# A change to a kernel

A Trainium2 kernel in Tile. Each change is traced through the code before it is run; then its result is given, and at the end why.

## The inputs

From the reference program:

~~~python
D_MODEL = 1024
BATCH = 1
SEQ = 1024
DEPTH = 1
DEC_BATCH = 8
DEC_SEQ = 1
PAST_LEN = 1024
PAGE_SIZE = 128
N_MEM = 256
NSA_HEADS = 8
NSA_KV_HEADS = 2
NSA_GROUP = NSA_HEADS // NSA_KV_HEADS
HEAD_DIM = 64
CMP_BLOCK = 32
CMP_STRIDE = 16
SEL_BLOCK = 64
SEL_TOP = 16
WINDOW = 512
Q_BLOCK = 128
N_KV_SLOTS = 4
FORCE_BONUS = 1e4
GLA_HEADS = 4
GLA_DK = 64
GLA_DV = 128
GLA_GATE_RANK = 16
GLA_GATE_TAU = 16.0
GLA_CHUNK = 64
X_HEADS = 4
X_HEAD_DIM = 128
N_BUCKETS = 32
MAX_DISTANCE = 128
D_FF = 2816
CONV_W = 3
N_BRANCH = 3
EPS = 1e-6
NEG_INF = -1e30
TINY = 1e-30
NSA_QW = NSA_HEADS * HEAD_DIM
NSA_KVW = 6 * NSA_KV_HEADS * HEAD_DIM
NSA_GW = 3 * NSA_HEADS
GLA_KW = GLA_HEADS * GLA_DK
GLA_VW = GLA_HEADS * GLA_DV
X_W = X_HEADS * X_HEAD_DIM
IN_SIZES = (NSA_QW, NSA_KVW, NSA_GW, GLA_KW, GLA_KW, GLA_VW, GLA_GATE_RANK, GLA_VW, X_W, N_BRANCH * D_MODEL)
D_IN = sum(IN_SIZES)
kernel_name = 'nsa_gla_memory_hybrid_step'
~~~

## The kernel

This version passes the check below. Parts that the changes do not touch are left out, as marked.

~~~python
from contextlib import ExitStack
import numpy as np
import concourse.bass as bass
import concourse.tile as tile
from concourse import mybir
FT = mybir.dt.float32
FR = mybir.dt.float32r
I32 = mybir.dt.int32
AF = mybir.ActivationFunctionType
OP = mybir.AluOpType
AX = mybir.AxisListType
PSUM = bass.MemoryType.PSUM
DRAM = bass.MemoryType.DRAM
P = 128
D = 1024
S = 1024
NB = 8
# ... lines 18 to 23 stand in the diff
C_AT = (5, 6, 8, 9)
LAG = 4
T_X = (3, 4, 1)
T_XD = 2
T_GLA = 4
T_NK = 1
T_Q = 20
T_MIX = 1
N_MIX = 5
# ... lines 33 to 35 left out
FF = 2816
FT_N = FF // P
# ... lines 38 to 47 left out
def _onehot(rel, ok):
    rel = np.asarray(rel).reshape(-1)
    ok = np.broadcast_to(np.asarray(ok).reshape(-1), rel.shape)
# ... lines 51 to 53 left out
def _const_tables():
# ... lines 55 to 75 left out
    f["s4"] = (p[:, None] % 32 == np.arange(32)[None, :])
# ... lines 77 to 80 left out
    for k, a in f.items():
        off[k] = (cols, a.shape[1])
        cols += a.shape[1]
# ... lines 84 to 87 left out
    wi = 8 * c8 + j8
# ... lines 89 to 106 left out
def body(ctx, tc, A):
    nc = tc.nc
    V, SC, G, PE, SY = nc.vector, nc.scalar, nc.gpsimd, nc.tensor, nc.sync
# ... lines 110 to 112 left out
    wp = ctx.enter_context(pool("wp"))
    dp = ctx.enter_context(tc.tile_pool(name="dp", bufs=1, space=DRAM))
# ... lines 115 to 120 left out
    def bank_t():
        return pt.tile([P, 512], FT, name="bt")
    def bank_s():
        return ps.tile([P, 512], FT, name="bs")
    turns = [0]
    def bank_f():
        turns[0] ^= 1
        return (bank_d, bank_t)[turns[0]]()
    def bank_o():
        return po.tile([P, 512], FT, name="bo")
    cb = cp.tile([P, _BIG.shape[1]], FT, name="cb")
# ... lines 132 to 135 left out
    def tr(out, in_):
        k, m = in_.shape
        if m > 64:
            PE.transpose(out, in_, ident[:k, :k])
        else:
            PE.matmul(out, in_, ident[:k, :k], start=True, stop=True)
    def skew(n, *stages):
        for i in range(n + max(lag for lag, _ in stages)):
# ... lines 144 to 148 left out
    def copy(out, in_):
        flip[0] ^= 1
        if flip[0]:
            SC.activation(out, in_, AF.Copy)
        else:
            V.tensor_copy(out, in_)
    def pcopy(out, in_):
        G.tensor_scalar(out, in_, 1.0, 0.0, op0=OP.mult, op1=OP.add)
    def rstd_of(pl, ss, n, dim):
        v = pl.tile([P, n], FT, name=f"rv{n}", bufs=3)
        r = pl.tile([P, n], FT, name=f"rr{n}", bufs=3)
        k = ss.shape[0]
        V.tensor_scalar(v[:k], ss, 1.0 / dim, EPS, op0=OP.mult, op1=OP.add)
        G.tensor_tensor(r[:k], v[:k], C("mhalf")[:k, :n], op=OP.pow)
        return r
    def split(hi, lo, src, eng=V):
        SC.activation(hi, src, AF.Copy)
        eng.tensor_tensor(lo, src, hi.bitcast(FT), op=OP.subtract)
    def weights(kt, fill, eng=V):
        raw = wp.tile([P, 1024], FT, name="wraw", bufs=3)
        hi = wp.tile([P, 1024], FR, name="whi", bufs=2)
        lo = wp.tile([P, 1024], FR, name="wlo", bufs=2)
        fill(raw.rearrange("p (k m) -> p k m", m=P)[:, :kt])
        n = kt * P
        split(hi[:, :n], lo[:, :n], raw[:, :n], eng)
        return hi.rearrange("p (k m) -> p k m", m=P), lo.rearrange("p (k m) -> p k m", m=P)
    def mm3(out, w, ah, al, kt):
        n, last = 0, 3 * kt - 1
        for k in range(kt):
# ... lines 178 to 187 stand in the diff
            evac(c, cs, b[:, :c1 - c0])
    def dense_chunk(ws, evacs, c, ah, al):
        c0, c1 = CHS[c]
        for w, evac in zip(ws, evacs):
            b = bank_d()[:, :c1 - c0]
            mm3(b, w, lambda k: ah(k)[:, c0:c1], lambda k: al(k)[:, c0:c1], 8)
            evac(c, slice(c0, c1), b)
    def colfill(wap, c0):
        v = wap.rearrange("(k p) m -> p k m", p=P)
        return lambda raw: SY.dma_start(raw, v[:, :, c0:c0 + P])
    def bcast(pl, name, ap, n):
        t = pl.tile([P, n], FT, name=name)
        SY.dma_start(t, bass.AP(tensor=ap.tensor, offset=ap.offset, ap=[[0, P], [1, n]]))
        return t
    def norm_stat(pl, xt, k):
        xn = pl.tile([P, D], FT, name="nxn", bufs=3)
        ss = pl.tile([P, 1], FT, name="nss", bufs=3)
        SC.activation(xn[:k], xt[:k], AF.Square, accum_out=ss[:k])
        return xn, rstd_of(pl, ss[:k], 1, D)
    def norm_apply(xt, xn, r, k, gb):
        V.scalar_tensor_tensor(xn[:k], xt[:k], r[:k, 0:1], gb[:k], op0=OP.mult, op1=OP.mult)
    def norm_rows(pl, xt, k, gb):
        xn, r = norm_stat(pl, xt, k)
        norm_apply(xt, xn, r, k, gb)
        return xn
    def bank_m():
        segs[0] = (segs[0] + 1) % 2
        return (bank_t, bank_s)[segs[0]]()
    def norm_turn(xn, k, hi, lo, t0, bank=bank_t):
        for h in range(2):
            b = bank()
            bv = b[:, :4 * k].rearrange("p (a t) -> p a t", t=k)
            for a in range(4):
                tr(bv[:, a], xn[:k, (4 * h + a) * P:(4 * h + a + 1) * P])
            split(hi[:, 4 * h:4 * h + 4, t0:t0 + k], lo[:, 4 * h:4 * h + 4, t0:t0 + k], bv)
    def norm_block(pl, xt, k, gb, hi, lo, t0):
        norm_turn(norm_rows(pl, xt, k, gb), k, hi, lo, t0)
    def rstd_heads(pl, tag, src, k, n, d, bufs=2):
        sq = pl.tile([P, n * d], FT, name=f"sq{tag}", bufs=bufs)
        SC.activation(sq[:k], src, AF.Square)
        ss = pl.tile([P, n], FT, name=f"ss{tag}", bufs=2)
        V.tensor_reduce(ss[:k], sq[:k].rearrange("p (a d) -> p a d", d=d), axis=AX.X, op=OP.add)
# ... lines 230 to 240 left out
    d_win = dp.tile([S, 256], FT, name="d_win")
    d_q = dp.tile([S, 512], FT, name="d_q")
    d_dec = dp.tile([NB, 1280], FT, name="d_dec")
    d_lr = dp.tile([16, NT], FT, name="d_lr")
    d_z = dp.tile([16 * P, NT], FT, name="d_z")
    d_g = dp.tile([24 * P, NT], FT, name="d_g")
    d_o = [dp.tile([512, S], FT, name=f"d_o{i}") for i in range(3)]
    d_v = dp.tile([NB, 512], FT, name="d_v")
    d_x1 = dp.tile([NT, D], FT, name="d_x1")
# ... lines 250 to 265 left out
    def fill_steps():
        def raw_copy(scale=1.0):
# ... lines 268 to 272 left out
        row = 0
        for c0, n, fn in ((C_XQ, 4, raw_copy()), (C_GQ, 2, raw_copy(0.125)), (C_GK, 2, raw_copy()),
                          (C_GV, 4, raw_copy()), (C_R, 4, silu2)):
# ... lines 276 to 281 left out
        for n, (c0, dst, row, fn) in enumerate(jobs):
# ... lines 283 to 298 left out
        for _ in range(n):
# ... lines 300 to 305 left out
    with pool("xp") as xp, pool("bt", side="right") as bt_:
        xts = []
        def xload(i):
            xts.append(xp.tile([P, D], FT, name="xt", bufs=3))
# ... lines 310 to 351 left out
        SY.dma_start(gqb, bass.AP(tensor=A["g_nsa_q"].tensor, offset=0, ap=[[0, P], [1, 64]]))
        V.tensor_scalar(gqb, gqb, 0.125, None, op0=OP.mult)
        SY.dma_start(gkb, bass.AP(tensor=A["g_nsa_k"].tensor, offset=0, ap=[[0, P], [64, 3], [1, 64]]))
        SY.dma_start(bfar, bass.AP(tensor=A["rel_bias"].tensor, offset=31 * 8, ap=[[0, P], [1, 8]]))
# ... lines 356 to 358 left out
    def cmp_weights(pl):
        pn = pl.tile([32, P], FT, name="pen")
        for s, nm in enumerate("kv"):
            src = A[f"cmp_{nm}_w1"]
# ... lines 363 to 368 left out
        V.tensor_scalar(w2, w2, 0.5, None, op0=OP.mult)
# ... lines 370 to 385 left out
    def mem_kv():
        with pool("xa") as xa:
# ... lines 388 to 392 left out
            for i in range(2):
                xt = mkv[:, i]
# ... lines 395 to 398 left out
            for half in range(2):
                mb = [bank_s(), bank_s()]
                for kk in range(4):
                    raw = wp.tile([P, 1024], FT, name="wraw", bufs=3)
                    hi = wp.tile([P, 1024], FR, name="whi", bufs=2)
                    lo = wp.tile([P, 1024], FR, name="wlo", bufs=2)
# ... lines 405 to 423 left out
    for i in range(2, 6):
        fill, evac = kvjob(i)
# ... lines 426 to 432 left out
        def qfill(raw, g=g):
# ... lines 434 to 436 left out
        dense(8, qfill, hh, hl, lambda c, cs, b, g=g: SC.activation(qT[g][:, cs], b, AF.Copy))
# ... lines 438 to 447 left out
    def nat_turn(i):
        k = P if i < 8 else NB
        ts = slice(i * P, i * P + k)
        b1, b2, bq = bank_t(), bank_t(), bank_s()
        row = atx.tile([P, 768], FT, name="krow", bufs=4)
# ... lines 453 to 482 left out
    def nat_norm(i):
        k = P if i < 8 else NB
        ts = slice(i * P, i * P + k)
        row, qn, r, vs = nat.pop(i)
# ... lines 487 to 490 left out
        SY.dma_start(d_q[ts] if i < 8 else d_dec[:, 768:], qn[:k])
        if i < 8:
            SY.dma_start(o_rows[ts], row[:, :512])
            SY.dma_start(d_win[ts], row[:, 512:])
            if i >= 4:
                SY.dma_start(o_win[(i - 4) * P:(i - 3) * P], row[:, 512:])
        else:
            SY.dma_start(o_rows_s, row[:k, :512])
            SY.dma_start(o_win_s[:, 511], row[:k, 512:])
            SY.dma_start(d_dec[:, :768], row[:k])
    skew(9, (0, lambda n: nat_turn((n + 8) % 9)), (2, lambda n: nat_norm((n + 8) % 9)))
    actx.close()
    def compress(pl, X, k):
        hb = bank_s()
        hv = hb[:, :4 * k].rearrange("p (a c) -> p a c", c=k)
        xT = {}
        def turn(n):
            s, jh = divmod(n, 2)
            t = xT[n] = pl.tile([P, 4, 2, P], FT, name="xT", bufs=2)
            for kv in range(2):
                Xs = X(s, kv, jh)
                b = bank_t()
                bvw = b[:, :4 * k].rearrange("p (a c) -> p a c", c=k)
                for a in range(4):
                    tr(bvw[:, a], Xs[:k, a * P:(a + 1) * P])
                copy(t[:, :, kv, :k], bvw)
                tick(TK[3])
        def mult(n):
            s, jh = divmod(n, 2)
            for j in range(4):
                PE.matmul(hv[:, 2 * s:2 * s + 2], w1[:, s, 4 * jh + j].rearrange("p r e -> p (r e)"), xT[n][:, j, :, :k],
                          start=jh == 0 and j == 0, stop=jh == 1 and j == 3)
        skew(4, (0, turn), (1, mult))
        up = pl.tile([64, 4, P], FT, name="cup", bufs=1)
        hid = pl.tile([64, 4, P], FT, name="chid", bufs=1)
        SC.activation(up[:, :, :k], hv[64:128], AF.Copy)
        V.memset(hid[:, :, k - 1:k], 0.0)
        V.tensor_tensor(hid[:, :, :k - 1], hv[0:64, :, :k - 1], up[:, :, 1:k], op=OP.add)
        for s in range(2):
            V.tensor_scalar(hid[:, 2 * s:2 * s + 2, :k], hid[:, 2 * s:2 * s + 2, :k], pec[:, s:s + 1], None, op0=OP.add)
        hx, ux = hid[:, :, :k], up[:, :, :k]
        SC.activation(ux, hx, AF.Square)
        V.tensor_scalar(ux, ux, 0.044715, 1.0, op0=OP.mult, op1=OP.add)
        V.tensor_tensor(ux, ux, hx, op=OP.mult)
        SC.activation(ux, ux, AF.Tanh, scale=0.7978845608028654)
        V.scalar_tensor_tensor(hx, ux, 1.0, hx, op0=OP.add, op1=OP.mult)
        tick(TK[4])
        ob = bank_s()
        for s in range(2):
            for kv in range(2):
                o = (2 * s + kv) * 64
                PE.matmul(ob[:k, o:o + 64], hid[:, 2 * s + kv, :k], w2[:, s], start=True, stop=True)
# ... lines 543 to 547 left out
                                   gkb[:k, 0], op0=OP.mult, op1=OP.mult)
        return kc, ob[:k, 128:256]
    def gate_in(m0, br, m):
        tg = m0.tile([P, NT], FT, name="tg", bufs=2)
        SY.dma_start(tg, d_g[(br * 8 + m) * P:(br * 8 + m + 1) * P])
        return tg
    def branch_in(m0, br, ot):
        for h in range(4):
# ... lines 556 to 562 stand in the diff
        vc2 = n0.tile([P, 2, 128], FT, name="vc2")
        kT = n0.tile([P, 2, S], FR, name="kT")
        kW = n0.tile([P, 2, 8, 192], FR, name="kW")
        vS = n0.tile([P, 2, 8, 128], FT, name="vS")
        nb_ = n0.tile([P, 8, 256], FT, name="nb_")
        cbi = n0.tile([P, 8, 120], FT, name="cbi")
        ebi = n0.tile([P, 8, 128], FT, name="ebi")
        with pool("nk", side="right") as nk_:
            for i in range(8):
# ... lines 572 to 574 left out
                ks = nk_.tile([P, 4, 2, 64], FR, name="ks", bufs=2)
                split(ks[:, :, 0], ks[:, :, 1], kn.rearrange("p a (k d) -> p (a k) d", d=64))
                tick(TK[6])
                b = bank_t()
                for a in range(4):
                    tr(b[:, a * P:(a + 1) * P], ks[:, a].rearrange("p x d -> p (x d)").bitcast(FT))
# ... lines 581 to 590 left out
            for h in range(8):
                V.tensor_scalar(ebi[:, h], C("edge"), bfar[:, h:h + 1], None, op0=OP.add)
            def mkX(s, kv, jh):
                X = nk_.tile([64, 512], FT, name="Xp", bufs=4)
                SY.dma_start(X.rearrange("c (j d) -> c j d", d=64), o_rows.rearrange("(c j) f -> c j f", j=16)[
                    :, 8 * jh:8 * jh + 8, s * 128 + kv * 64:s * 128 + kv * 64 + 64])
                return X
            kc, vps = compress(nk_, mkX, 64)
            V.memset(vc2, 0.0)
            SC.activation(vc2[:64, 0], vps, AF.Copy)
            V.tensor_copy(vc2[64:128, 1], vps)
            kcs = nk_.tile([64, 2, 2, 64], FR, name="kcs")
            split(kcs[:, :, 0], kcs[:, :, 1], kc[:64].rearrange("p (a d) -> p a d", d=64))
            tick(TK[7])
            b = bank_t()
            for kv in range(2):
                tr(b[:, kv * 64:kv * 64 + 64], kcs[:, kv].rearrange("p a d -> p (a d)").bitcast(FT))
            for kv in range(2):
                copy(kW[:, kv, :, :64], b[:, None, kv * 64:kv * 64 + 64].to_broadcast([P, 8, 64]))
        groups = [(qb, gp) for qb in QB for gp in range(2)]
        npl = nctx.enter_context(pool("np", side="right"))
        rings = [npl.ring(21 * 1024, name="pring")] * 2
        qt = nsa_q(npl, *groups[0])
        tick(TK[8])
        late = []
        for n, (qb, gp) in enumerate(groups):
# ... lines 617 to 621 left out
                nql = nctx.enter_context(pool("nq", side="right"))
                rings = [nql.ring(35 * 1024, name="qring"), rings[0]]
            env = (npl, rings, kT, kW, vS, vc2, nb_, cbi, ebi)
            st = dict(qb=qb, gp=gp, qt=qt)
            fore = list(nsa_scores(st, *env))
            if n + 1 < len(groups):
                fore.insert(len(fore) // 2, lambda n=n: st.update(nxt=nsa_q(npl, *groups[n + 1])))
            back = late[:-LAG] if LAG and n > 1 else late
# ... lines 630 to 635 stand in the diff
            for j, step in enumerate(fore):
                step()
                if n < N_MIX:
                    tick(TK[9])
                while done < len(back) * (j + 1) // len(fore):
                    back[done]()
                    done += 1
            qt = st.get("nxt")
# ... lines 644 to 647 left out
        return mctx, m0, ot, tgs
    def nsa_q(npl, qb, gp, bufs=2):
# ... lines 650 to 653 left out
        qt = npl.tile([P, 2, 4, P], FR, name="qt", bufs=bufs)
        b = bank_t()
        for i in range(4):
            tr(b[:, i * P:(i + 1) * P], qn[:, i].rearrange("p u d -> p (u d)"))
        split(qt[:, 0], qt[:, 1], b.rearrange("p (i t) -> p i t", t=P))
        return qt
    def nsa_scores(st, npl, rings, kT, kW, vS, vc2, nb_, cbi, ebi):
# ... lines 661 to 666 left out
        st["S"] = [None] * 4
        st["W"] = [None] * 4
# ... lines 669 to 675 left out
        def cols(a, b):
            return lambda bank: bank[:, a:b]
        def pair(bank):
            return bank[:, :384].rearrange("p (x c) -> p x c", c=192)
        def segment(i, kaps, ops, cnt):
            segs[0] = (segs[0] + 1) % 5
            bank = (bank_s, bank_d)[segs[0] % 2]()
            for o, kap in kaps:
                for x in range(2):
                    PE.matmul(o(bank), qt[:, x, i], kap, start=x == 0, stop=x == 1)
            for br, o, dst, bias in ops:
                c = cnt[br]
                V.tensor_tensor_reduce(out=dst, in0=o(bank), in1=bias, scale=-1.0,
                                       scalar=3e38 if c[0] == 0 else pp[:, i, c[2] + c[0] - 1:c[2] + c[0]],
                                       op0=OP.add, op1=OP.min,
# ... lines 691 to 693 left out
        def expo(i, br, t):
            SC.activation(t, t, AF.Exp, bias=nm[:, i, br:br + 1], scale=-1.0, accum_out=sm[:, i, br:br + 1])
        def rescale(i, br, t):
            G.tensor_scalar(t, t, rs[:, i, br:br + 1], gv[:, i // 2, i % 2, br:br + 1], op0=OP.mult, op1=OP.mult)
        T = nk * P
        cut = [0, T] if T <= 512 else [0, min(512, T - 256), T]
        u0 = (7 - qb) * 8
        for i in range(4):
# ... lines 702 to 706 left out
            def sel(c0, c1, i=i, kv=kv, cnt=cnt, far=far, nbh=nbh):
                if c0 == 0:
                    st["S"][i] = rings[0].tile([P, T], FT, name="s_s")
# ... lines 710 to 732 left out
                t = st["W"][i] = rings[1].tile([P, nw * P], FT, name="s_w")
# ... lines 734 to 767 left out
    def nsa_blocks(st, npl, rings, kT, kW, vS, vc2, nb_, cbi, ebi):
# ... lines 769 to 790 left out
        def mult(n):
# ... lines 792 to 806 left out
            ot = npl.tile([P, 256], FT, name="ot", bufs=2)
# ... lines 808 to 816 left out
    def nsa_decode(dn):
# ... lines 818 to 831 left out
        SY.dma_start(bias, bass.AP(tensor=d_dbias.tensor, offset=d_dbias.offset, ap=[[0, 4], [SW, 8], [1, SW]]))
# ... lines 833 to 851 left out
        for t in range(4):
# ... lines 853 to 863 left out
            def mkX(s, kv, jh, Gt=Gt):
                X = dn.tile([P, 512], FT, name="Xd", bufs=2)
# ... lines 866 to 941 left out
            s3 = Sd[:, :1024].rearrange("p (j c) -> p j c", c=64)
# ... lines 943 to 1001 left out
    def xatt():
        with pool("xk", side="right") as xk:
# ... lines 1004 to 1022 left out
            with pool("xb", side="right") as xa:
# ... lines 1024 to 1055 left out
                def score(n):
                    i, hf = divmod(n, 2)
# ... lines 1058 to 1070 left out
                    for x in range(2):
                        h = 2 * hf + x
                        SC.activation(pr[:, x], b[:, x * 256:(x + 1) * 256], AF.Exp, bias=nm[:, x:x + 1],
                                      scale=xr[:, h * 8 + i:h * 8 + i + 1], accum_out=sm[:, x:x + 1])
# ... lines 1075 to 1078 left out
                def turn(n):
                    tb = bank_t()
# ... lines 1081 to 1085 left out
                def mult(n):
                    i, hf = divmod(n, 2)
# ... lines 1088 to 1094 left out
                    if hf:
                        ot = xa.tile([P, 512], FT, name="xot", bufs=2)
# ... lines 1097 to 1100 left out
            with pool("xd", side="right") as xd:
# ... lines 1102 to 1108 left out
                def turn(b):
# ... lines 1110 to 1113 left out
                    for m in range(2):
                        tb = bank_t()
# ... lines 1116 to 1134 left out
                for m in range(2):
                    tb = bank_t()
# ... lines 1137 to 1149 left out
                tb = bank_t()
                tr(tb[:, :P], on)
                V.tensor_copy(odec[:, 2], tb[:, :P].rearrange("p (h c) -> p h c", c=32)[:, :, :NB])
    def gla():
        with pool("gp", side="right") as gpl:
# ... lines 1155 to 1247 left out
            def pair(c):
                ab = bank_s()
                kt_ = gpl.tile([P, 2, P], FT, name="kt_", bufs=2)
                tb = bank_t()
# ... lines 1252 to 1287 left out
            def turn(c):
                on = mid[c]
                tb = bank_t()
                for h in range(4):
                    tr(tb[:, h * P:(h + 1) * P], on[:, h * P:(h + 1) * P])
                of = gpl.tile([P, 4, P], FT, name="gof", bufs=1)
                V.scalar_tensor_tensor(of, tb.rearrange("p (h t) -> p h t", t=P), go, rT[:, :, c * P:(c + 1) * P],
                                       op0=OP.mult, op1=OP.mult)
                SY.dma_start(d_o[1].rearrange("(h p) t -> p h t", p=P)[:, :, c * P:(c + 1) * P], of)
# ... lines 1297 to 1299 left out
        with pool("gdl", side="right") as gdl:
# ... lines 1301 to 1304 left out
            SY.dma_start(rd, d_z[12 * P:16 * P].rearrange("(h p) t -> p h t", p=P)[:, :, S:])
# ... lines 1306 to 1312 left out
            for b in range(NB):
                for a in range(2):
                    for h2 in range(2):
                        hs = slice(h2 * 64, h2 * 64 + 64)
# ... lines 1317 to 1319 left out
            for b in range(NB):
# ... lines 1321 to 1325 left out
                for a in range(2):
                    V.tensor_scalar(sd[:, b, a], sd[:, b, a], ed[:, a, b:b + 1], None, op0=OP.mult)
                    V.scalar_tensor_tensor(sd[:, b, a], vb[:, a], gsm[:, 4 + a, b:b + 1], sd[:, b, a],
                                           op0=OP.mult, op1=OP.add)
# ... lines 1330 to 1332 left out
                    PE.matmul(ob[r0:r0 + 32, :P], qz[:, a, b], sd[:, b, a], start=b < 4 and a == 0,
# ... lines 1334 to 1340 left out
            tb = bank_t()
            tr(tb[:, :P], on)
            for h in range(4):
                src = tb[:, :P].rearrange("p (m x h) -> p x m h", m=4, h=4)[:, 0:2, :, h]
                V.scalar_tensor_tensor(odec[:, 1, h].rearrange("p (x m) -> p x m", x=2), src, go,
# ... lines 1346 to 1350 left out
    m0ctx, m0, ot, tgs = nsa()
    mctx = ExitStack()
    fq = ctx.enter_context(pool("fq", side="right"))
    wk = mctx.enter_context(pool("wk", side="right"))
    w_o = A["w_o"].rearrange("(k p) m -> k p m", p=P)
    owt = []
    def w_out(pl):
        k = len(owt)
        raw = wp.tile([P, 1024], FT, name="wraw", bufs=3)
# ... lines 1360 to 1374 stand in the diff
                if n == 2 and m in (3, 5):
                    w_out(wk)
                tg = tgs.pop(0) if tgs else gate_in(m0, br, m)
                def wfill(raw, m=m, br=br, wname=wname):
                    if br:
                        SY.dma_start(raw, A[wname].rearrange("(k p) m -> p k m", p=P)[:, :, m * P:(m + 1) * P])
                    else:
                        v = A[wname].rearrange("(k g d) m -> k d g m", k=2, d=64)
                        for kv in range(2):
                            SY.dma_start(raw[kv * 64:kv * 64 + 64], v[kv, :, :, m * P:(m + 1) * P])
                def mevac(c, cs, b, m=m, n=n, tg=tg):
                    if n == 0:
                        V.scalar_tensor_tensor(acc[:, m, cs], tg[:, cs], 1.0, b, op0=OP.add, op1=OP.mult)
                        return
                    tmp = mo.tile([P, CW], FT, name="mtmp", bufs=2)[:, :b.shape[-1]]
                    V.scalar_tensor_tensor(tmp, tg[:, cs], 1.0, b, op0=OP.add, op1=OP.mult)
                    if n == 1:
# ... lines 1392 to 1402 stand in the diff
            w_out(wo)
        gffn = bcast(wo, "gffn", A["g_ffn"], D)
        cwt = fq.tile([P, 4, FT_N], FT, name="cwt")
        gl = [fq.tile([P, 10, n], FT, name=f"gl{n}") for n in (12, 10)]
        scT = fq.tile([P, FT_N, 16], FT, name="scT")
        cwn = fs.tile([4 * FT_N, P], FT, name="cwn")
        SY.dma_start(cwn[:3 * FT_N], A["conv_w"].rearrange("w (f p) -> (w f) p", p=P))
        SY.dma_start(cwn[3 * FT_N:], A["conv_b"].rearrange("(f p) -> f p", p=P))
# ... lines 1411 to 1421 stand in the diff
            SY.dma_start(xt[:k], xsrc[i] if i < 8 else xdec)
            for hf in range(2):
                cs = slice(hf * 512, (hf + 1) * 512)
                b = bank_s()
                if i == 8:
                    for j in range(8):
                        for w_ in range(2):
                            PE.matmul(b[:40], mst[:, j], owt[j][w_][:, cs], start=j + w_ == 0, stop=j + w_ == 8)
# ... lines 1430 to 1438 stand in the diff
                    norm_turn(*prev)
            if i == 2:
                b = bank_t()
                tr(b[:, :4 * FT_N], cwn)
                V.tensor_copy(cwt.rearrange("p w f -> p (w f)"), b[:, :4 * FT_N])
                b = bank_t()
                for f in range(FT_N):
# ... lines 1446 to 1452 stand in the diff
    fp = ctx.enter_context(pool("fp"))
# ... lines 1454 to 1561 stand in the diff
        "g_x_k", "w_nsa_out", "w_gla_out", "w_x_out", "w_o", "g_ffn", "w_up", "conv_w", "conv_b", "w_down"]
_OUTS = [("y_p", (1, 1024, 1024)), ("y_s", (8, 1, 1024)), ("rows_p", (1, 1024, 4, 2, 64)),
         ("win_p", (1, 512, 2, 2, 64)), ("gla_p", (1, 4, 64, 128)), ("conv_p", (1, 2, 2816)),
         ("mem_kv_p", (1, 256, 2, 4, 128)), ("rows_s", (8, 1, 4, 2, 64)), ("win_s", (8, 512, 2, 2, 64)),
         ("gla_s", (8, 4, 64, 128)), ("conv_s", (8, 2, 2816))]
def build(inputs):
    import concourse.bacc as bacc
    nc = bacc.Bacc("TRN2", target_bir_lowering=False, num_devices=1)
    arrays = {n: np.ascontiguousarray(inputs[n]) for n in _INS}
    arrays["big"], arrays["oh"] = _BIG, _OH
    A = {}
    for n, a in arrays.items():
        A[n] = nc.dram_tensor(f"in_{n}", a.shape, mybir.dt.from_np(a.dtype), kind="ExternalInput").ap()
    for n, shape in _OUTS:
        A[n] = nc.dram_tensor(f"out_{n}", shape, FT, kind="ExternalOutput").ap()
# ... lines 1577 to 1580 left out
def kernel(**inputs):
# ... lines 1582 to 1584 left out
    return tuple(r.results[0][f"out_{n}"] for n, _ in _OUTS)
~~~

## The check

Each version is built for the chip and then run in the instruction-level simulator with its race detector on. The run must end, and the outputs must be finite and agree with the reference within bounds. A version can fail by a data race, a semaphore race, a deadlock, NaN or inf, wrong values, a read of memory that it has not written, or a refusal by the build. The simulator fills memory that was never written with NaN and refuses most reads of bytes that still belong to an earlier tile. Tile gives a tile its slot at its first write; tiles of one tag take their slots in the order in which the code first writes them, while other ready work may be reordered; a deadlock over slots is found when the kernel is built. The race detector takes semaphore waits and drains, with what follows from them, as order. Queue order serves between TensorE's matmuls and transposes, except in the row-tile case below; on another engine it does not order a compute instruction's write after an earlier compute instruction's read, whatever the distance. It also counts as data races, when nothing orders them, two engines on one PSUM bank and 32-partition quadrant, reads included; two matmuls from different row tiles of one tiling mode into one bank and quadrant; and two Pool instructions in which different Q7 cores both read or both write the same 16 partitions, the cores being counted from each operand's start partition. A wait on an engine's compute instruction covers its earlier compute instructions. Most reads of SBUF or PSUM bytes last written under another tensor's name are refused, padding included.

## Change 1, to the kernel above

~~~diff
--- before.py
+++ after.py
@@ -18,6 +18,8 @@
 NT = S + NB
 CHS = ((0, 384), (384, 768), (768, NT))
 CW = 384
+HW = 520
+QUARTERS = ((0, 256), (256, 512), (512, 772), (772, NT))
 QB = (0, 1, 2, 3, 7, 6, 5, 4)
 BT = (0, 0, 0, 0, 0, 0, 2, 2, 4, 6, 7, 8)
 W_AT = (2, 3)
@@ -178,10 +180,9 @@
             for a, b in ((w[0], ah), (w[0], al), (w[1], ah)):
                 PE.matmul(out, a[:, k], b(k), start=n == 0, stop=n == last)
                 n += 1
-    def dense(kt, fill, ah, al, evac, chunks=(0, 1, 2), bank=None):
+    def dense(kt, fill, ah, al, evac, chs=CHS, bank=None):
         w = weights(kt, fill)
-        for c in chunks:
-            c0, c1 = CHS[c]
+        for c, (c0, c1) in enumerate(chs):
             b = (bank or bank_d)()
             cs = slice(c0, c1)
             mm3(b[:, :c1 - c0], w, lambda k: ah(k)[:, cs], lambda k: al(k)[:, cs], kt)
@@ -556,7 +557,7 @@
             of = m0.tile([P, NT], FT, name="of", bufs=2)
             SY.dma_start(of[:, :S], d_o[br][h * P:(h + 1) * P])
             V.tensor_copy(of[:, S:], odec[:, br, h])
-            split(ot[:, h], ot[:, 4 + h], of)
+            split(ot[0][:, h], ot[1][:, h], of)
     def nsa():
         nctx = ExitStack()
         n0 = nctx.enter_context(pool("n0", side="right"))
@@ -630,6 +631,7 @@
             rest = late[len(back):]
             if n == len(groups) - 2:
                 ot = m0.tile([P, 8, NT], FR, name="oo")
+                ot = ot[:, :4], ot[:, 4:]
                 branch_in(m0, 2, ot)
                 tgs = [gate_in(m0, 2, m) for m in range(2)]
             done = 0
@@ -1360,15 +1362,18 @@
         SY.dma_start(raw, w_o[k])
         owt.append((pl.tile([P, D], FR, name=f"oh{k}"), pl.tile([P, D], FR, name=f"ol{k}")))
         split(*owt[k], raw)
+    def fq_tile(name, dt=FR):
+        return fq.tile([P, 8 * HW], dt, name=name)
     with pool("mo") as mo:
         acc = mo.tile([P, 8, NT], FT, name="acc")
         for n, (br, wname) in enumerate(((2, "w_x_out"), (1, "w_gla_out"), (0, "w_nsa_out"))):
             if n == 1:
-                ot = fq.tile([P, 8, NT], FR, name="m_lo")
+                ot = [fq_tile(f"ml{x}")[:, :4 * NT].rearrange("p (k t) -> p k t", t=NT) for x in range(2)]
             elif n == 2:
                 ot = m0.tile([P, 8, NT], FR, name="oo")
-                m_hi = fq.tile([P, 8, NT], FR, name="m_hi")
-                m_lo = fq.tile([P, 8, NT], FR, name="m_lo")
+                ot = ot[:, :4], ot[:, 4:]
+                mh, ml = [[fq_tile(f"{a}{x}").rearrange("p (k t) -> p k t", t=HW) for x in range(2)]
+                          for a in ("mh", "ml")]
             if n:
                 branch_in(m0, br, ot)
             for m in range(8):
@@ -1392,11 +1397,12 @@
                         G.tensor_tensor(acc[:, m, cs], acc[:, m, cs], tmp, op=OP.add)
                         return
                     V.tensor_tensor(tmp, acc[:, m, cs], tmp, op=OP.add)
-                    SC.activation(m_hi[:, m, cs], tmp, AF.Copy, scale=0.5)
-                    V.scalar_tensor_tensor(m_lo[:, m, cs], tmp, 0.5, m_hi[:, m, cs].bitcast(FT),
+                    x, ls = c // 2, slice(cs.start - c // 2 * 512, cs.stop - c // 2 * 512)
+                    SC.activation(mh[x][:, m, ls], tmp, AF.Copy, scale=0.5)
+                    V.scalar_tensor_tensor(ml[x][:, m, ls], tmp, 0.5, mh[x][:, m, ls].bitcast(FT),
                                            op0=OP.mult, op1=OP.subtract)
-                dense(4, wfill, lambda k: ot[:, k], lambda k: ot[:, 4 + k], mevac, bank=bank_f)
-    f_hi, f_lo = m_hi, m_lo
+                dense(4, wfill, lambda k: ot[0][:, k], lambda k: ot[1][:, k], mevac,
+                      chs=QUARTERS if n == 2 else CHS, bank=bank_f)
     m0ctx.close()
     with pool("fs", side="right") as fs, pool("wo") as wo:
         while len(owt) < 8:
@@ -1411,11 +1417,13 @@
         scn = fs.tile([16, FF], FT, name="scn")
         SY.dma_start(scn, A["state_conv"].rearrange("b t f -> (b t) f"))
         prev = None
+        carry = fq.tile([P, FT_N, 2], FT, name="carry")
+        V.memset(carry, 0.0)
         mst = wo.tile([P, 8, 40], FR, name="mst")
         V.memset(mst.bitcast(FT), 0.0)
-        V.tensor_copy(mst[:, :, 0:8], m_hi[:, :, S:])
-        V.tensor_copy(mst[:, :, 32:40], m_lo[:, :, S:])
-        for i in range(9):
+        V.tensor_copy(mst[:, :, 0:8], mh[1][:, :, 512:])
+        V.tensor_copy(mst[:, :, 32:40], ml[1][:, :, 512:])
+        for i in (0, 1, 2, 3, 8, 4, 5, 6, 7):
             k = P if i < 8 else NB
             ts = slice(i * P, i * P + k)
             xt = wo.tile([P, D], FT, name="x2", bufs=3)
@@ -1430,9 +1438,10 @@
                     V.tensor_tensor(xt[:k, cs], xt[:k, cs], b[32:40], op=OP.add)
                 else:
                     n = 0
+                    x, ls = i // 4, slice(i % 4 * P, i % 4 * P + P)
                     for j in range(8):
-                        for a_, w_ in ((m_hi, 0), (m_lo, 0), (m_hi, 1)):
-                            PE.matmul(b[:k], a_[:, j, ts], owt[j][w_][:, cs], start=n == 0, stop=n == 23)
+                        for a_, w_ in ((mh, 0), (ml, 0), (mh, 1)):
+                            PE.matmul(b[:k], a_[x][:, j, ls], owt[j][w_][:, cs], start=n == 0, stop=n == 23)
                             n += 1
                 V.tensor_tensor(xt[:k, cs], xt[:k, cs], b[:k], op=OP.add)
                 if hf == 0 and prev:
@@ -1446,7 +1455,8 @@
                     tr(b[:, f * 16:(f + 1) * 16], scn[:, f * P:(f + 1) * P])
                 V.tensor_copy(scT.rearrange("p f t -> p (f t)"), b[:, :FT_N * 16])
             SY.dma_start(d_x1[ts], xt[:k])
-            prev = norm_rows(wo, xt, k, gffn), k, f_hi, f_lo, i * P
+            x = min(i // 4, 1)
+            prev = norm_rows(wo, xt, k, gffn), k, mh[x], ml[x], i * P - 512 * x
         norm_turn(*prev)
     mctx.close()
     SY.dma_start(A["conv_s"][:, 0], A["state_conv"][:, 1])
@@ -1454,108 +1464,228 @@
     sizes = (3, 3, 3, 3, 3, 3, 2, 2)
     groups = [list(range(sum(sizes[:g]), sum(sizes[:g + 1]))) for g in range(len(sizes))]
     assert groups[-1][-1] == FT_N - 1
-    yacc = fp.tile([P, 8, NT], FT, name="yacc")
-    GW = 2 + S + 24
-    fh = lambda k: f_hi[:, k]
-    fl = lambda k: f_lo[:, k]
-    ups = {}
-    def devac(gi, m, c, cs, b):
+    QN = HW // 2
+    GW = 2 + HW + 24
+    tops = fp.tile([P, 8, 4 * QN], FR, name="tops")
+    def blocks(ph, q):
+        return [[[t[ph][:, 4 * r:4 * r + 4, c * q:(c + 1) * q] for t in (mh, ml)] for c in range(2)] for r in range(2)]
+    def t_view(i, q):
+        return [tops[:, 2 * i + x].rearrange("p (k t) -> p k t", t=QN)[:, :, :q] for x in range(2)]
+    def form(ph, q, tmp):
+        v = tmp.rearrange("p (a k t) -> p a k t", k=4, t=QN)
+        ta, tb, tc_, td = [v[:, a, :, :q] for a in range(4)]
+        (b11, b12), (b21, b22) = [[[x.bitcast(FT) for x in b] for b in row] for row in blocks(ph, q)]
+        V.tensor_tensor(td, b12[0], b12[1], op=OP.add)
+        G.tensor_tensor(tc_, b22[0], b22[1], op=OP.add)
+        V.tensor_tensor(ta, td, b11[0], op=OP.subtract)
+        V.tensor_tensor(ta, ta, b11[1], op=OP.subtract)
+        V.tensor_tensor(tb, tc_, ta, op=OP.subtract)
+        split(*t_view(1, q), tb)
+        G.tensor_tensor(td, tc_, td, op=OP.subtract)
+        split(*t_view(2, q), td)
+        split(*t_view(0, q), ta)
+        V.tensor_tensor(tc_, b21[0], tb, op=OP.subtract)
+        G.tensor_tensor(tc_, tc_, b21[1], op=OP.add)
+        split(*t_view(3, q), tc_)
+    turn3 = [0]
+    def w_half(src, eng=V):
+        turn3[0] = (turn3[0] + 1) % 3
+        if turn3[0]:
+            t = wp.tile([P, 1024], FR, name=("whi", "wlo")[turn3[0] - 1], bufs=2)
+        else:
+            t = fp.tile([P, 1024], FR, name="whl", bufs=2)
+        hi, lo = t[:, :512], t[:, 512:]
+        split(hi, lo, src, eng)
+        return hi.rearrange("p (k m) -> p k m", m=P), lo.rearrange("p (k m) -> p k m", m=P)
+    def plain(ph, q, raw, gx_, dv, us, n1):
+        for r, g in ((raw[1], 1), (raw[0], 0)):
+            hi = wp.tile([P, 1024], FR, name="whi", bufs=2)
+            lo = wp.tile([P, 1024], FR, name="wlo", bufs=2)
+            split(hi, lo, r)
+            w = [x.rearrange("p (k m) -> p k m", m=P) for x in (hi, lo)]
+            for c in range(2):
+                b = bank_f()[:, :q]
+                cs = slice(c * q, (c + 1) * q)
+                mm3(b, w, lambda k: mh[ph][:, k, cs], lambda k: ml[ph][:, k, cs], 8)
+                if not g:
+                    SC.activation(us[:, c], b, AF.Copy)
+                elif c == 0:
+                    SC.activation(gx_[:, 2:2 + q], b, AF.Copy)
+                else:
+                    SC.activation(gx_[:, 2 + q:2 + q + n1], b[:, :n1], AF.Copy)
+                    if ph:
+                        V.tensor_copy(dv[:, :, 2], b[:, n1:])
+    def strassen(ph, q, raw, gx_, dv, us, n1):
+        (b11, b12), (b21, b22) = blocks(ph, q)
+        t1, t2, t3, t4 = [t_view(i, q) for i in range(4)]
+        p1, u2, u4 = [fp.tile([P, QN], FT, name=n)[:, :q] for n in ("p1", "u2", "u4")]
+        X, W, Z = [bank_f() for _ in range(3)]
+        (a11, a12), (a21, a22) = [(r[:, :512], r[:, 512:]) for r in raw]
+        s1, s2, s3, s4 = [fp.tile([P, 512], FT, name="sw", bufs=4) for _ in range(4)]
+        G.tensor_tensor(s1, a21, a22, op=OP.add)
+        G.tensor_tensor(s2, s1, a11, op=OP.subtract)
+        G.tensor_tensor(s3, a11, a21, op=OP.subtract)
+        G.tensor_tensor(s4, a12, s2, op=OP.subtract)
+        def product(bank, src, b, start, stop, eng=V):
+            w = w_half(src, eng)
+            n = 0
+            for k in range(4):
+                for wi, x in ((0, 0), (0, 1), (1, 0)):
+                    PE.matmul(bank[:, :q], w[wi][:, k], b[x][:, k], start=start and n == 0, stop=stop and n == 11,
+                              skip_group_check=not start)
+                    n += 1
+        product(X, a11, b11, True, True)
+        SC.activation(p1, X[:, :q], AF.Copy)
+        product(W, s2, t2, True, True)
+        V.tensor_tensor(u2, W[:, :q], p1, op=OP.add)
+        product(Z, s3, t3, True, True)
+        product(W, s1, t1, False, True)
+        V.tensor_tensor(u4, W[:, :q], p1, op=OP.add)
+        V.tensor_tensor(gx_[:, 2 + q:2 + q + n1], Z[:, :n1], u4[:, :n1], op=OP.add)
+        if ph:
+            V.tensor_tensor(dv[:, :, 2], Z[:, n1:q], u4[:, n1:], op=OP.add)
+        product(X, a12, b21, False, True)
+        SC.activation(us[:, 0], X[:, :q], AF.Copy)
+        product(Z, a22, t4, False, True)
+        V.tensor_tensor(gx_[:, 2:2 + q], Z[:, :q], u2, op=OP.add)
+        product(W, s4, b22, False, True)
+        V.tensor_tensor(us[:, 1], W[:, :q], p1, op=OP.add)
+    def up(ph, f):
+        q = QH[ph]
+        raw = []
+        for c0 in (f * P, FF + f * P):
+            raw.append(wp.tile([P, 1024], FT, name="wraw", bufs=3))
+            colfill(A["w_up"], c0)(raw[-1].rearrange("p (k m) -> p k m", m=P))
+        gx_ = fp.tile([P, GW], FT, name="gx_", bufs=1)
+        us_ = fp.tile([P, HW], FT, name="us", bufs=1)[:, :2 * q]
+        us = us_.rearrange("p (c t) -> p c t", t=q)
+        ng = 2 * q - (NB if ph else 0)
+        dv = gx_[:, 2 + ng:2 + ng + 24].rearrange("p (b x) -> p b x", x=3)
+        V.tensor_copy(gx_[:, 0:2], carry[:, f])
+        if ph:
+            V.tensor_copy(dv[:, :, 0:2], scT[:, f].rearrange("p (b t) -> p b t", t=2))
+        n1 = ng - q
+        if f == 0:
+            plain(ph, q, raw, gx_, dv, us, n1)
+        else:
+            strassen(ph, q, raw, gx_, dv, us, n1)
+        n = ng + (24 if ph else 0)
+        if ph:
+            V.tensor_copy(gl[f // 12][:, 0:2, f % 12], gx_[:, ng:ng + 2])
+            V.tensor_copy(gl[f // 12][:, 2:10, f % 12], dv[:, :, 2])
+            n -= 2
+        else:
+            V.tensor_copy(carry[:, f], gx_[:, ng:ng + 2])
+        cv = fp.tile([P, GW], FT, name="cv", bufs=1)
+        G.tensor_scalar(cv[:, :n], gx_[:, :n], cwt[:, 0, f:f + 1], cwt[:, 3, f:f + 1], op0=OP.mult, op1=OP.add)
+        V.scalar_tensor_tensor(cv[:, :n], gx_[:, 1:n + 1], cwt[:, 1, f:f + 1], cv[:, :n], op0=OP.mult, op1=OP.add)
+        V.scalar_tensor_tensor(cv[:, :n], gx_[:, 2:n + 2], cwt[:, 2, f:f + 1], cv[:, :n], op0=OP.mult, op1=OP.add)
+        SC.activation(cv[:, :n], cv[:, :n], AF.Gelu_apprx_tanh)
+        a_hi = fp.tile([P, 2 * QN], FR, name="a_hi", bufs=5)[:, :2 * q]
+        a_lo = fp.tile([P, 2 * QN], FR, name="a_lo", bufs=5)[:, :2 * q]
+        G.tensor_tensor(us_[:, :ng], cv[:, :ng], us_[:, :ng], op=OP.mult)
+        if ph:
+            cvd = cv[:, 2 + ng:2 + ng + 24].rearrange("p (b x) -> p b x", x=3)[:, :, 0]
+            G.tensor_tensor(us_[:, ng:], cvd, us_[:, ng:], op=OP.mult)
+        split(a_hi, a_lo, us_)
+        return a_hi, a_lo
+    def w_dn(gi):
+        return A["w_down"].rearrange("(f p) m -> p f m", p=P)[:, groups[gi][0]:groups[gi][-1] + 1]
+    def down(gi, ats, yacc, q):
+        n = len(ats) * P
+        for m in range(8):
+            raw = fp.tile([P, 384], FT, name="draw", bufs=2)
+            hi = fp.tile([P, 384], FR, name="dhi", bufs=2)
+            lo = fp.tile([P, 384], FR, name="dlo", bufs=2)
+            SY.dma_start(raw[:, :n].rearrange("p (k m) -> p k m", m=P), w_dn(gi)[:, :, m * P:(m + 1) * P])
+            split(hi[:, :n], lo[:, :n], raw[:, :n])
+            w = [x.rearrange("p (k m) -> p k m", m=P) for x in (hi, lo)]
+            for c in range(2):
+                cs = slice(c * q, (c + 1) * q)
+                b = bank_s()[:, :q]
+                mm3(b, w, lambda k: ats[k][0][:, cs], lambda k: ats[k][1][:, cs], len(ats))
+                devac(gi, yacc, m, cs, b)
+    def devac(gi, yacc, m, cs, b):
         if gi == 0:
             SC.activation(yacc[:, m, cs], b, AF.Copy)
         else:
             V.tensor_tensor(yacc[:, m, cs], yacc[:, m, cs], b, op=OP.add)
-    def w_dn(gi):
-        return A["w_down"].rearrange("(f p) m -> p f m", p=P)[:, groups[gi][0]:groups[gi][-1] + 1]
-    def down(gi):
-        ats = ups.pop(gi)
-        for m in range(8):
-            dense(len(ats), lambda raw: SY.dma_start(raw, w_dn(gi)[:, :, m * P:(m + 1) * P]),
-                  lambda k: ats[k][0], lambda k: ats[k][1],
-                  lambda c, cs, b: devac(gi, m, c, cs, b), bank=bank_s)
-    for gi, grp in enumerate(groups):
-        ats = ups[gi] = []
-        for f in grp:
-            gx_ = fp.tile([P, GW], FT, name="gx_", bufs=2)
-            V.memset(gx_[:, 0:2], 0.0)
-            dv = gx_[:, 2 + S:].rearrange("p (b x) -> p b x", x=3)
-            V.tensor_copy(dv[:, :, 0:2], scT[:, f].rearrange("p (b t) -> p b t", t=2))
-            def gevac(c, cs, b, gx_=gx_, dv=dv):
-                n = b.shape[-1] - (NB if c == 2 else 0)
-                SC.activation(gx_[:, 2 + cs.start:2 + cs.start + n], b[:, :n], AF.Copy)
-                if c == 2:
-                    V.tensor_copy(dv[:, :, 2], b[:, n:])
-            dense(8, colfill(A["w_up"], FF + f * P), fh, fl, gevac, bank=bank_f)
-            V.tensor_copy(gl[f // 12][:, 0:2, f % 12], gx_[:, S:S + 2])
-            V.tensor_copy(gl[f // 12][:, 2:10, f % 12], dv[:, :, 2])
-            cv = fp.tile([P, GW], FT, name="cv", bufs=2)
-            n = GW - 2
-            G.tensor_scalar(cv[:, :n], gx_[:, :n], cwt[:, 0, f:f + 1], cwt[:, 3, f:f + 1], op0=OP.mult, op1=OP.add)
-            V.scalar_tensor_tensor(cv[:, :n], gx_[:, 1:n + 1], cwt[:, 1, f:f + 1], cv[:, :n], op0=OP.mult, op1=OP.add)
-            V.scalar_tensor_tensor(cv[:, :n], gx_[:, 2:n + 2], cwt[:, 2, f:f + 1], cv[:, :n], op0=OP.mult, op1=OP.add)
-            SC.activation(cv[:, :n], cv[:, :n], AF.Gelu_apprx_tanh)
-            a_hi = fp.tile([P, NT], FR, name="a_hi", bufs=5)
-            a_lo = fp.tile([P, NT], FR, name="a_lo", bufs=5)
-            cvd = cv[:, 2 + S:2 + S + 24].rearrange("p (b x) -> p b x", x=3)[:, :, 0]
-            def uevac(c, cs, b, cv=cv, cvd=cvd, a_hi=a_hi, a_lo=a_lo):
-                w = b.shape[-1]
-                n = w - (NB if c == 2 else 0)
-                t = fp.tile([P, CW], FT, name="au", bufs=2)
-                V.tensor_tensor(t[:, :n], cv[:, cs.start:cs.start + n], b[:, :n], op=OP.mult)
-                if c == 2:
-                    V.tensor_tensor(t[:, n:w], cvd, b[:, n:], op=OP.mult)
-                split(a_hi[:, cs], a_lo[:, cs], t[:, :w])
-            dense(8, colfill(A["w_up"], f * P), fh, fl, uevac, bank=bank_f)
-            ats.append((a_hi, a_lo))
-            if gi and f == grp[0]:
-                down(gi - 1)
+    def y_load(i, hf):
+        k = P if i < 8 else NB
+        xt = spare[:, 512 * (2 * (i % 4) + hf):][:, :512]
+        SY.dma_start(xt[:k], d_x1[i * P:i * P + k, hf * 512:(hf + 1) * 512])
+        return xt
+    def y_half(yacc, t0, i, hf, xt):
+        k = P if i < 8 else NB
+        cs = slice(hf * 512, (hf + 1) * 512)
+        b = bank_t()
+        for a in range(4):
+            tr(b[:k, a * P:(a + 1) * P], yacc[:, 4 * hf + a, i * P - t0:i * P - t0 + k])
+        V.tensor_tensor(xt[:k], xt[:k], b[:k], op=OP.add)
+        dst = A["y_p"].rearrange("b (i p) d -> (b i) p d", p=P)[i] if i < 8 else A["y_s"].rearrange("b t d -> (b t) d")
+        SY.dma_start(dst[:, cs], xt[:k])
+    QH = (256, QN)
+    yflat = fp.tile([P, 8 * HW], FT, name="y0")
+    last = len(groups) - 1
+    form(0, QH[0], yflat)
+    ats = {}
+    for ph in range(2):
+        q = QH[ph]
+        if ph:
+            yflat = fq_tile("ml0", FT)
+        yacc = yflat.rearrange("p (m t) -> p m t", t=HW)
+        for gi, grp in enumerate(groups):
+            ats[gi] = []
+            for f in grp:
+                ats[gi].append(up(ph, f))
+                if gi and f == grp[0]:
+                    down(gi - 1, ats.pop(gi - 1), yacc, q)
+        if ph == 0:
+            spare = fq_tile("mh0", FT)
+            form(1, QN, spare)
+            down(last, ats.pop(last), yacc, q)
+            for i in range(4):
+                for hf in range(2):
+                    y_half(yacc, 0, i, hf, y_load(i, hf))
+            y0 = yflat
     wl = []
     for k in range(2):
         raw = wp.tile([P, 1024], FT, name="wraw", bufs=3)
         hi = wp.tile([P, 1024], FR, name="whi", bufs=2)
         lo = wp.tile([P, 1024], FR, name="wlo", bufs=2)
-        SY.dma_start(raw, w_dn(gi)[:, k])
+        SY.dma_start(raw, w_dn(last)[:, k])
         split(hi, lo, raw)
         wl.append((hi, lo))
-    x_3 = fp.tile([P, 3, D], FT, name="x_3")
-    for i in range(3):
-        SY.dma_start(x_3[:, i], d_x1[i * P:(i + 1) * P])
-    xl = fq.tile([P, 8, NT], FR, name="m_hi").bitcast(FT)
-    for i in range(3, 8):
-        SY.dma_start(xl[:, i, :D], d_x1[i * P:(i + 1) * P])
-    SY.dma_start(xl[:NB, 0, :D], d_x1[S:])
+    xl = y0[:, :4096].rearrange("p (i d) -> p i d", d=D)
+    for i in range(4):
+        SY.dma_start(xl[:, i], d_x1[(4 + i) * P:(5 + i) * P])
+    x8 = [y_load(8, hf) for hf in range(2)]
     for x in range(2):
         f0, n = (0, 12) if x == 0 else (12, 10)
         b = bank_t()
         tr(b[:10 * n, :P], gl[x].rearrange("p t f -> p (t f)"))
-        go_ = fp.tile([P, P], FT, name="go_", bufs=2)
+        go_ = fp.tile([P, P], FT, name="go_", bufs=1)
         V.tensor_copy(go_[:10 * n], b[:10 * n, :P])
         for dst, r0, t in ((A["conv_p"].rearrange("b t (f p) -> (b t) f p", p=P), 0, 2),
                            (A["conv_s"][:, 1].rearrange("b (f p) -> b f p", p=P), 2 * n, 8)):
             SY.dma_start(dst[:, f0:f0 + n], go_[r0:r0 + t * n])
-    def y_half(i, hf):
-        k = P if i < 8 else NB
-        cs = slice(hf * 512, (hf + 1) * 512)
-        xt = x_3[:, i, cs] if i < 3 else xl[:, i % 8, cs]
-        b = bank_t()
-        for a in range(4):
-            tr(b[:k, a * P:(a + 1) * P], yacc[:, 4 * hf + a, i * P:i * P + k])
-        V.tensor_tensor(xt[:k], xt[:k], b[:k], op=OP.add)
-        dst = A["y_p"].rearrange("b (i p) d -> (b i) p d", p=P)[i] if i < 8 else A["y_s"].rearrange("b t d -> (b t) d")
-        SY.dma_start(dst[:, cs], xt[:k])
-    for c, (c0, c1) in enumerate(CHS):
-        cs = slice(c0, c1)
+    at = ats.pop(last)
+    for c in range(2):
+        cs = slice(c * q, (c + 1) * q)
         for m in range(8):
             ms = slice(m * P, (m + 1) * P)
-            b = bank_s()[:, :c1 - c0]
+            b = bank_s()[:, :q]
             n = 0
             for k in range(2):
                 for w_, a_ in ((0, 0), (0, 1), (1, 0)):
-                    PE.matmul(b, wl[k][w_][:, ms], ats[k][a_][:, cs], start=n == 0, stop=n == 5)
+                    PE.matmul(b, wl[k][w_][:, ms], at[k][a_][:, cs], start=n == 0, stop=n == 5)
                     n += 1
-            devac(gi, m, c, cs, b)
+            devac(last, yacc, m, cs, b)
             if m % 4 == 3:
-                for i in ((0, 1, 2), (3, 4, 5), (6, 7, 8))[c]:
-                    y_half(i, m // 4)
+                hf = m // 4
+                for i in ((4, 5), (6, 7, 8))[c]:
+                    y_half(yacc, 512, i, hf, x8[hf] if i == 8 else
+                           xl[:, i - 4, hf * 512:(hf + 1) * 512])
 _INS = ["x_prompt", "x_sample", "cache_kv", "cache_win", "state_gla", "state_conv", "cache_mem", "page_table",
         "mem_prompt", "g_mix", "w_in", "g_nsa_q", "g_nsa_k", "cmp_k_pe", "cmp_k_w1", "cmp_k_w2", "cmp_v_pe",
         "cmp_v_w1", "cmp_v_w2", "rel_bias", "w_gla_gate", "b_gla_gate", "g_gla_o", "g_mem", "w_mem_kv", "g_x_q",
~~~

### Trace

1. The diff, hunk by hunk.
 - Constants: `HW = 520` and `QUARTERS`, four token chunks 256, 256, 260, 260.
 - `dense`: takes a list of chunk pairs.
 - `branch_in` and the `oo` tile: `ot` becomes a pair of 4-row halves.
 - Mixing: `m_hi`/`m_lo` become four `fq` tiles `mh0 mh1 ml0 ml1` of 4160 elements; `mevac` writes them by token half.
 - Output projection: `carry`, `mst` sources, block order 0 1 2 3 8 4 5 6 7, and reads and norm writes by half.
 - FFN: two token phases. `tops` and `form` hold transformed operands, `strassen` makes seven products in three banks, `plain` handles f = 0. The convolution runs per phase with `carry`; `down` has its own weight tags.
 - Tail: outputs per phase, `spare` on tag `mh0`, `yflat` on tag `ml0`, `y0` reused for x1 loads.

2. Chunks and halves. Do the quarters land in the right half? c=0: x=0, ls 0:256. c=1: x=0, 256:512. c=2: x=1, 0:260. c=3: x=1, 260:520. Widths stay within `mtmp` (384) and a bank (512 fp32). At n=1 the flat view needs 4*1032 = 4128 of 4160 elements. Columns 512:520 of half 0 are unwritten; the phase 0 reads stop at 2*256 = 512. Closed by `QH = (256, QN)`.

3. Output projection. `mh[1][:, :, 512:]` is 8 columns, tokens 1024..1031, written by c=3. Block 8 reads `mst`, which was copied before the loop. Blocks 4..7 read half 1 at `i % 4 * P`. Could a norm overwrite m that is still needed? After block 3 comes 8, whose norm writes columns 512:520, which no later block reads. Block 4's norm writes 0:128 of half 1, after both of block 4's hf passes. Closed by `prev` being turned during the next block.

4. Space. Old `fp`: yacc 33024, gx_ 8400, cv 8400, a_hi/a_lo 41280, au 3072, x_3 12288, go_ 1024, in all 107488 B. New: tops 33280, y0 16640, whl 8192, sw 8192, p1/u2/u4 3120, draw/dhi/dlo 9216, gx_ 2184, cv 2184, us 2080, a_hi/a_lo 20800, go_ 512, in all 106400 B. `fq` grows by 512 + 176 B. The FFN phase shrinks by 400 B. The mixing and projection phases grow by under 1 KiB; the constants' width is left out, so that total cannot be formed.

5. Is the algebra right? With A rows u and g: s1=a21+a22, s2=s1-a11, s3=a11-a21, s4=a12-s2. `form` gives t1=b12-b11, t2=b22-t1, t3=b22-b12, t4=b21-t2. X: a11·b11, then + a12·b21 = C11. W: s2·t2, + s1·t1, + s4·b22, and adding p1 gives C12. Z: s3·t3; adding u4 gives C22. Then Z + a22·t4, which carries the negated sign, plus u2 gives C21. All four match Winograd's form.

6. PSUM. `product(W, s1, t1, False, True)` has no start flag. By the Trainium skill's PSUM page, a matmul without `first_mm` adds where the bit is set; W's first product had start=True over the same q columns, and VectorE and ScalarE reads leave the bits alone. Each of X, W and Z has its own bank, so no start clears another's bits. Three `bank_f` calls put two tiles on one of the tags `bank_d`/`bank_t` and one on the other; those pools' depths are left out. VectorE's adds each take one PSUM input and one from SBUF.

7. Slots. `turn3` goes 1, 2, 0: whi, wlo, whl, two buffers each, and each product's matmuls precede the third reuse. `a_hi` has 5 slots: three from the previous group plus one new, then `down` frees three. `wraw` has 3, with 2 live per `up`. First writes follow code order. `spare` first writes `mh0` in `form(1)`, after every phase 0 use of `mh[0]`. `ml0` is first written as yacc by `devac` in phase 1. No cycle is visible.

8. Convolution, phase 0. q=256, ng=512, n1=256. `gx_` is written 0:2 from `carry`, 2:258 and 258:514. n=512, so the three taps read up to 514. `carry[:, f]` takes gx_[512:514], tokens 510 and 511. `us_[:, :512]` is fully written. Closed.

9. Convolution, phase 1. q=260, ng=520-8=512, n1=252. `gx_` is written 0:2, 2:262, 262:514; `dv` is gx_[514:538] as 8 triples, entries 0:2 from `scT` and entry 2 from the last 8 columns. All of 0:538 is written. How far does `cv` reach? `n = ng + (24 if ph else 0)` gives 536. Then, under `if ph:`, `n -= 2` gives 534. So `cv[:, :n]` is written at 0..533 by the Pool operation, both VectorE operations and the Gelu.

10. What is read? `cvd = cv[:, 2 + ng:2 + ng + 24]...[:, :, 0]` takes columns 514 + 3b. b=0: 514. b=3: 523. b=6: 532, written. b=7: 535, beyond 533. Could the old count explain this? There GW=2+S+24 and `n = GW - 2` = S+24 = 1048, while its last cvd column was 2+S+21 = 1047, inside. The matching new value is ng+24 = 536, last index 535. The extra subtraction takes away exactly the columns 534 and 535.

11. Does anything else write column 535 of `cv`? The tile is [P, 546]; phase 0 wrote only 0..511 of each instance, phase 1 only 0..533. No memset covers it. `G.tensor_tensor(us_[:, ng:], cvd, us_[:, ng:], op=OP.mult)` therefore reads, in every partition, a word that no `cv` instance ever wrote. It holds either the untouched fill or bytes of a tile from a pool that used the space earlier. This happens at f=0 of phase 1 on every schedule.

12. Remaining places. The tail reads `xl` after four full DMAs and `x8[:8]` after its load; y0 is free, since phase 0's `y_half` transposes precede. `y_half(yacc, 512, 8, ...)` takes columns 512:520, inside 520. These close.

13. Weighing. No earlier fault was found in the projection, the algebra or phase 0; the unseen bank depths and constant width remain as small risks. The certain fault is the read of cv[:, 535] for the eighth sample row, never written. The simulator should stop there as a read of unwritten or foreign bytes, ahead of any NaN being reported in `y_s`.

Verdict before the run: it reads memory that it has not written, or goes out of bounds (chance of passing: 3 in 100).

### Result

The version read memory that it had not written, or went out of bounds.

~~~text
RuntimeError: Attempt to read data for sbuf tensor cv_19841 (id: 2368) accessed memory that's potentially conflicting with
  - x2_14516 (line 1429, 
~~~

## Trying a fix

Steps 9 to 11 found it: `cvd` reads column 535, past `n` = 534. `cv_19841` is that tile; `x2_14516`, made at line 1429 in the closed pool `wo`, likely last held those bytes. The message is cut there. `n` must stay 536.

~~~diff
--- before.py
+++ after.py
@@ -1574,5 +1574,4 @@
             V.tensor_copy(gl[f // 12][:, 0:2, f % 12], gx_[:, ng:ng + 2])
             V.tensor_copy(gl[f // 12][:, 2:10, f % 12], dv[:, :, 2])
-            n -= 2
         else:
             V.tensor_copy(carry[:, f], gx_[:, ng:ng + 2])
~~~

With `n` at 536, `cv` is written through column 535, the last one `cvd` takes. The third tap reads `gx_` through 537, which `dv` fills, and both tiles are 546 wide. No space, tile or slot changes. Most of phase 1 and the tail run behind the old stop, so a race or a bound on the Strassen sums could still show there; their recount closes. Chance of passing: 84 in 100.

The patched version passed the check.

The run confirms the cause: with one line removed the whole check passes, phase 1 and the tail included, though the patched version was not run on a chip. The patch cures the fault, since the taps now write every column that `cvd` reads. It gives up nothing of the change and adds no order. That `x2` last held the bytes was given as likely, with the pools' placement unseen. The printed lines show no other place to mend.

## Why change 1 failed

The deciding rule is the check's own: most reads of bytes that still belong to an earlier tile are refused, and the read of `cvd` by `G.tensor_tensor` is one of them. Before the change `n = GW - 2` gave S + 24 = 1048 columns, and the last one that `cvd` took was 1047. There `GW` was exactly the filled width of `gx_`; the new count already starts from `ng + 24`, so nothing had to be taken off again.

A chip would be harmed too (not run): by the code, stale bytes would be multiplied into the eighth sample's activation and so reach `y_s`.

The trace in hindsight. The forecast was right, by the right cause; steps 9 to 11 decided it. Step 11 left open whether the bytes were untouched or foreign; the message points to foreign bytes and names `x2` as the tile they may conflict with, though it is cut there. The doubts of steps 4, 6 and 7 about space, left-out bank depths and slots were settled by the build, which the unpatched version had already passed when the simulator stopped it. The trace named no second fault, and the run showed none.

To carry over. When a whole-sequence convolution is split into phases and its width is recomputed, compare the last column the strided decode view reads with the last column the taps write, in each phase.
